# A change to a kernel

A Trainium2 kernel in Tile. Each change is traced through the code before it is run; then its result is given, and at the end why.

## The inputs

From the reference program:

~~~python
D_MODEL = 1024
BATCH = 1
SEQ = 512
DEPTH = 1
GRID_W = 64
CTX_LEN = 256
EPS = 1e-6
MLA_HEADS = 8
MLA_NOPE = 64
MLA_ROPE = 32
MLA_V_HEAD = 64
MLA_Q_LORA = 384
MLA_KV_LORA = 256
MLA_WIDTH = MLA_HEADS * MLA_V_HEAD
MLA_SCALE = (MLA_NOPE + MLA_ROPE) ** -0.5
ROPE_AXIS_DIM = MLA_ROPE // 2
ROPE_THETA = 10000.0
Q_BLOCK = 128
GLA_HEADS = 4
GLA_HEAD_K = 128
GLA_HEAD_V = 128
GLA_KEY = GLA_HEADS * GLA_HEAD_K
GLA_VALUE = GLA_HEADS * GLA_HEAD_V
GLA_QSCALE = GLA_HEAD_K ** -0.5
GATE_RANK = 16
GATE_NORM = 16.0
GLA_CHUNK = 64
D_FF = 2816
CONV_W = 3
IN_SPLITS = (MLA_Q_LORA, MLA_KV_LORA, MLA_ROPE, GLA_KEY, GLA_KEY, GLA_VALUE, GLA_VALUE, 2 * GATE_RANK, 2 * D_MODEL)
IN_COLS = sum(IN_SPLITS)
kernel_name = "hybrid_mla_gla_convglu_dit"
_drawn_inputs = setup_inputs
def setup_inputs(seed: int = 0) -> dict:
    key = jax.random.key(seed)
    ks = jax.random.split(key, 24)
    f32 = jnp.float32
    def normal(k, shape, s=1.0):
        return s * jax.random.normal(k, shape, f32)
    def dense(k, shape, fan_in, gain=1.0):
        return normal(k, shape, gain * fan_in ** -0.5)
    def norm_gain(k, shape):
        return 1.0 + normal(k, shape, 0.05)
    return {
        "x": normal(ks[0], (BATCH, SEQ, D_MODEL)),
        "c": normal(ks[1], (BATCH, D_MODEL)),
        "ctx": normal(ks[2], (BATCH, CTX_LEN, D_MODEL)),
        "c_ctx": normal(ks[3], (D_MODEL,)),
        "w_ada": dense(ks[4], (DEPTH, D_MODEL, 6 * D_MODEL), D_MODEL, 0.5),
        "b_ada": normal(ks[5], (DEPTH, 6 * D_MODEL), 0.01),
        "norm1_g": norm_gain(ks[6], (DEPTH, D_MODEL)),
        "w_in": dense(ks[7], (DEPTH, D_MODEL, IN_COLS), D_MODEL),
        "q_norm_g": norm_gain(ks[8], (DEPTH, MLA_Q_LORA)),
        "w_uq": dense(ks[9], (DEPTH, MLA_Q_LORA, MLA_HEADS * (MLA_NOPE + MLA_ROPE)), MLA_Q_LORA),
        "kv_norm_g": norm_gain(ks[10], (DEPTH, MLA_KV_LORA)),
        "w_ukv": dense(ks[11], (DEPTH, MLA_KV_LORA, MLA_HEADS * (MLA_NOPE + MLA_V_HEAD)), MLA_KV_LORA),
        "gla_w_decay": dense(ks[12], (DEPTH, 2, GATE_RANK, GLA_KEY), GATE_RANK),
        "gla_b_decay": normal(ks[13], (DEPTH, 2, GLA_KEY), 0.1),
        "gla_norm_g": norm_gain(ks[14], (DEPTH, GLA_HEAD_V)),
        "w_br_mla": dense(ks[15], (DEPTH, MLA_WIDTH, D_MODEL), MLA_WIDTH),
        "w_br_gla": dense(ks[16], (DEPTH, GLA_VALUE, D_MODEL), GLA_VALUE),
        "w_out": dense(ks[17], (DEPTH, D_MODEL, D_MODEL), D_MODEL),
        "norm2_g": norm_gain(ks[18], (DEPTH, D_MODEL)),
        "w_up": dense(ks[19], (DEPTH, D_MODEL, 2 * D_FF), D_MODEL),
        "conv_w": dense(ks[20], (DEPTH, CONV_W, CONV_W, D_FF), CONV_W * CONV_W),
        "conv_b": normal(ks[21], (DEPTH, D_FF), 0.01),
        "w_down": dense(ks[22], (DEPTH, D_FF, D_MODEL), D_FF),
        "final_g": norm_gain(ks[23], (D_MODEL,)),
    }
def setup_inputs(seed=0):
    import zlib
    import numpy as np
    out = dict(_drawn_inputs(seed))
    spreads = {}
    factors = {'ctx': 3.775,
     'c_ctx': 3.183,
     'b_ada': 5.415,
     'norm1_g': 4.866,
     'q_norm_g': 8.0,
     'w_uq': 4.111,
     'kv_norm_g': 8.0,
     'gla_w_decay': 3.211,
     'gla_b_decay': 8.0,
     'gla_norm_g': 8.0,
     'norm2_g': 3.533,
     'conv_b': 43.178}
    for name, (base, spread) in spreads.items():
        noise = np.random.default_rng([zlib.crc32(name.encode()), seed]).standard_normal(out[name].shape)
        drawn = base * np.exp(spread * noise) if base else spread * noise
        out[name] = jnp.asarray(drawn.astype(out[name].dtype))
    for name, factor in factors.items():
        out[name] = (out[name] * factor).astype(out[name].dtype)
    return out
~~~

## The kernel

This version passes the check below. Parts that the changes do not touch are left out, as marked.

~~~python
from contextlib import ExitStack
import numpy as np
import concourse.bass as bass
import concourse.tile as tile
from concourse import mybir
from concourse._compat import with_exitstack
F32 = mybir.dt.float32
F32R = mybir.dt.float32r
I32 = mybir.dt.int32
AF = mybir.ActivationFunctionType
ALU = mybir.AluOpType
AX = mybir.AxisListType
T = 512
C = 256
D = 1024
KT = 8
NH = 8
# ... lines 18 to 23 stand in the diff
CQ, CKV, CKR, CGQ, CGK, CGV, CGR, CLOW, CGA, CGB = (
    0, 384, 640, 672, 1184, 1696, 2208, 2720, 2752, 3776)
ROWS = [("c", 8), ("c_ctx", 8), ("norm1_g", 8), ("b_ada", 48), ("q_norm_g", 3), ("kv_norm_g", 2),
        ("gla_norm_g", 1), ("gla_b_decay", 8), ("norm2_g", 8), ("conv_b", 22)]
ROW0 = {}
_r = 0
for _n, _k in ROWS:
    ROW0[_n] = _r
    _r += _k
NROWS = _r
NROW1 = ROW0["q_norm_g"]
def _constants():
# ... lines 36 to 46 left out
    ac = (t % 64).astype(np.float32)[:, None] * inv
    cos = np.concatenate([np.cos(ar), np.cos(ar), np.cos(ac), np.cos(ac)], 1).astype(np.float32)
    sin = np.concatenate([-np.sin(ar), np.sin(ar), -np.sin(ac), np.sin(ac)], 1).astype(np.float32)
# ... lines 50 to 58 left out
def block_kernel(ctx: ExitStack, tc: tile.TileContext, p, out):
    nc = tc.nc
    pinned, behind = set(), {}
    class Engine:
        def __init__(self, name, eng):
            self.name, self.eng = name, eng
        def __getattr__(self, op):
            fn = getattr(self.eng, op)
# ... lines 67 to 73 left out
    V, A, G, PE, SY = (Engine("V", nc.vector), Engine("A", nc.scalar), Engine("G", nc.gpsimd),
                       Engine("PE", nc.tensor), Engine("SY", nc.sync))
    cnt = [0]
    def tl(pool, shape, dt, tag, bufs=None):
        cnt[0] += 1
        kw = {} if bufs is None else {"bufs": bufs}
        return pool.tile(shape, dt, name=f"{tag}_{cnt[0]}", tag=tag, **kw)
    cpool = ctx.enter_context(tc.tile_pool(name="cpool", bufs=1))
    small = ctx.enter_context(tc.tile_pool(name="small", bufs=2))
    s4 = ctx.enter_context(tc.tile_pool(name="s4", bufs=30))
    st = ctx.enter_context(tc.tile_pool(name="st", bufs=4))
    psp = ctx.enter_context(tc.tile_pool(name="psp", bufs=4, space=bass.MemoryType.PSUM))
    A.preload_act_table_set("natural_log_exp_and_others")
    def pb():
        return tl(psp, [128, 512], F32, "pb", 4)
    def p2():
        return tl(psp, [128, 1024], F32, "p2", 2)
    def S4(shape, dt=F32R):
        return tl(s4, shape, dt, "s4")
    def S4f():
        return S4([128, 1024], F32)
    def sm(n, tag, bufs=2):
        return tl(small, [128, n], F32, tag, bufs)
    def raw_tile():
        return tl(st, [128, 1024], F32, "raw", 3)
# ... lines 99 to 102 left out
    def tt(eng, out_, a, b, op):
        return eng.tensor_tensor(out=out_, in0=a, in1=b, op=op)
    def sub(eng, out_, a, b):
        eng.tensor_tensor(out=out_, in0=a, in1=b, op=ALU.subtract)
    def split(hi, lo, src, eng=None):
        A.copy(hi, src)
        sub(eng or G, lo, src, f(hi))
    def mm3(o, sh, sl, mh, ml, first, last):
        PE.matmul(o, lhsT=sh, rhs=mh, start=first, stop=False)
        PE.matmul(o, lhsT=sh, rhs=ml, start=False, stop=False)
        return PE.matmul(o, lhsT=sl, rhs=mh, start=False, stop=last)
    def mm(o, a, b, first=True, last=True):
        PE.matmul(o, lhsT=a, rhs=b, start=first, stop=last)
    def k3(t_, k, n):
        return t_[:, 0:k * n].rearrange("p (k n) -> p k n", k=k)
    def grp(ap, a):
        return ap.rearrange("p (a b) -> p a b", a=a)
    def rep(ap, a):
        return ap.rearrange("p (a b) -> p a b", a=1).broadcast_to([ap.shape[0], a, ap.shape[1]])
    def each(ap, n):
        return ap.rearrange("p (a b) -> p a b", b=1).broadcast_to([ap.shape[0], ap.shape[1], n])
    def rstd(ss, n, inv_n):
        v, r, t = sm(n, f"rv{n}"), sm(n, f"rr{n}"), sm(n, f"rt{n}")
        V.tensor_scalar(out=v, in0=ss, scalar1=inv_n, scalar2=EPS, op0=ALU.mult, op1=ALU.add)
        V.tensor_scalar(out=r.bitcast(I32), in0=v.bitcast(I32), scalar1=-0.5, scalar2=1597463007.0,
                        op0=ALU.mult, op1=ALU.add)
        V.tensor_scalar(out=v, in0=v, scalar1=-0.5, scalar2=None, op0=ALU.mult)
        for _ in range(3):
            if n == 1:
                V.tensor_scalar(out=t, in0=r, scalar1=r, scalar2=v, op0=ALU.mult, op1=ALU.mult)
                V.tensor_scalar(out=r, in0=t, scalar1=1.5, scalar2=r, op0=ALU.add, op1=ALU.mult)
            else:
                tt(V, t, r, r, ALU.mult)
                tt(V, t, t, v, ALU.mult)
                V.scalar_tensor_tensor(out=r, in0=t, scalar=1.5, in1=r, op0=ALU.add, op1=ALU.mult)
        return r
    def rstd_exp(ss, n, inv_n, v=None):
        r, t = sm(n, f"rr{n}"), sm(n, f"rt{n}")
        if v is None:
            v = sm(n, f"rv{n}")
            V.tensor_scalar(out=v, in0=ss, scalar1=-0.5 * inv_n, scalar2=-0.5 * EPS, op0=ALU.mult, op1=ALU.add)
        A.activation(r, v, AF.Ln, scale=-2.0)
        A.activation(r, r, AF.Exp, scale=-0.5)
        if n == 1:
            V.tensor_scalar(out=t, in0=r, scalar1=r, scalar2=v, op0=ALU.mult, op1=ALU.mult)
            V.tensor_scalar(out=r, in0=t, scalar1=1.5, scalar2=r, op0=ALU.add, op1=ALU.mult)
        else:
            tt(V, t, r, r, ALU.mult)
            tt(V, t, t, v, ALU.mult)
            V.scalar_tensor_tensor(out=r, in0=t, scalar=1.5, in1=r, op0=ALU.add, op1=ALU.mult)
# ... lines 153 to 156 left out
    w_brm, w_brg, w_out, w_up, w_down = (view("w_br_mla"), view("w_br_gla"), view("w_out"), view("w_up"),
# ... lines 158 to 163 left out
    def split_w(r, n=1024, eng=None):
        h, l = whl()
        split(h[:, 0:n], l[:, 0:n], r[:, 0:n], eng)
        return h, l
# ... lines 168 to 210 left out
    def mod_small(acc, dst, add_cols, mul_cols):
        ps = pb()
# ... lines 213 to 228 left out
    def mod_bcast(acc, dst):
        ps = pb()
# ... lines 231 to 233 left out
    def mod_begin(tile_, acc=None):
# ... lines 235 to 248 left out
    def proj(w, ps, tokens=lat, n=512):
        wh, wl = k3(w[0], 8, 128), k3(w[1], 8, 128)
        for k in range(KT):
            h_, l_ = tokens(k)
# ... lines 253 to 261 left out
    with tc.tile_pool(name="e1", bufs=1) as e1:
# ... lines 263 to 273 left out
        def load_rows(eng, name, k):
            src = p[name]
            if name == "c_ctx":
                src = src.rearrange("(a b) -> a b", b=128)
            elif name == "gla_b_decay":
                src = src[0].rearrange("x (a b) -> (x a) b", b=128)
            else:
                src = src.rearrange("x (a b) -> (x a) b", b=128)
            r0 = ROW0[name]
            eng.dma_start(out=pk[r0:r0 + k, :] if r0 < NROW1 else pk2[r0 - NROW1:r0 - NROW1 + k, :], in_=src)
# ... lines 284 to 291 left out
        def load_x(t):
            xs[t] = S4([128, 1024], F32)
            src = p["x"][0, t * 128:(t + 1) * 128, :] if t < 4 else p["ctx"][0, (t - 4) * 128:(t - 3) * 128, :]
# ... lines 295 to 317 left out
        def split_wq(k):
            r3 = grp(wq_raw[k], 8)
            h_, l_ = whl()
# ... lines 321 to 334 left out
        def load_misc():
            src = k3(raw_tile(), 8, 128)
# ... lines 337 to 360 left out
        def decay_weights():
# ... lines 362 to 364 left out
            for d in range(2):
                yield
                rw = slice(64 * d, 64 * d + 16)
                G.tensor_copy(wd2[rw, 0, :], r[rw, 0:512])
                yield
                sub(G, wd2[rw, 1, :], r[rw, 0:512], f(wd2[rw, 0, :]))
                for n in range(3):
                    SY.dma_start(out=f(wst)[64 * d + 16 * n:64 * d + 16 * n + 16, 512 * d:512 * d + 512],
# ... lines 373 to 384 left out
        two, single = [p2(), p2()], [pb() for _ in range(4)]
# ... lines 386 to 400 left out
        def factors(j, rows):
            mm(mp[:, 0:4], rows, sel)
            V.tensor_scalar(out=shc[:, j, :], in0=mp[:, 0:2], scalar1=col("b_ada", j), scalar2=None, op0=ALU.add)
            V.tensor_scalar(out=scc[:, j, :], in0=mp[:, 2:4], scalar1=b1sc[:, j:j + 1], scalar2=col("norm1_g", j),
                            op0=ALU.add, op1=ALU.mult)
# ... lines 406 to 412 left out
        def modulated(j, ctx_, t0, n, tp):
# ... lines 414 to 416 left out
            h_, l_ = cxt(j) if ctx_ else lat(j, t0 * 128, n * 128)
            V.tensor_copy(h_, ht[:, 0:128 * n])
            sub(V, l_, ht[:, 0:128 * n], f(h_))
        def kv_w(j, k):
            return [kvw[j // 4][i][:, j % 4, k * 128:(k + 1) * 128] for i in range(2)]
        def kv_latents(j, a, b):
            h_, l_ = lat(j, a, b - a)
            for k in range(2):
                mm3(kb_[k][:, a:b], *kv_w(j, k), h_, l_, j == 0 and a == 0, j == 7)
        def q_latents(j, a, b, k0=0, k1=3):
            h_, l_ = lat(j, a, b - a)
            for k in range(k0, k1):
                ws = slice(k * 128, (k + 1) * 128)
                mm3(qb_[k][:, a:b], wj[j][0][:, ws], wj[j][1][:, ws], h_, l_, j == 0 and a == 0, j == 7)
        def fill(ps, n, width=256):
            for _ in range(n):
                mm(ps[:, 0:width], filler[:, 0:128], filler[:, 0:width])
        pinned |= {"PE", "V", "A", "G", "SY"}
        for name, k in ROWS[0:4]:
            load_rows(A, name, k)
        SY.dma_start(out=cst[:, 0:132], in_=p["consts"][:, 0:132])
# ... lines 438 to 453 left out
        A.activation(se, cc, AF.Exp, scale=-1.0)
        V.tensor_scalar(out=se, in0=se, scalar1=1.0, scalar2=None, op0=ALU.add)
        V.reciprocal(sc_, se)
        tt(V, csilu, cc[:, 0:8], sc_[:, 0:8], ALU.mult)
        V.tensor_copy(cstat[0][:, :, 0], csilu)
        tt(V, cstat[0][:, :, 1], cc[:, 8:16], sc_[:, 8:16], ALU.mult)
        G.tensor_copy(cstat[1][:, :, 2:4], cstat[0][:, :, 0:2])
# ... lines 461 to 464 left out
        for dst, j in ((b1sc, 8), (b2sc, 32)):
            V.tensor_scalar(out=dst, in0=pcol[:, ROW0["b_ada"] + j:ROW0["b_ada"] + j + 8], scalar1=1.0, scalar2=None,
                            op0=ALU.add)
# ... lines 468 to 489 left out
        tp = columns(1, 0, 0, 4)
        kv_latents(0, 256, 512)
        factors(1, rows)
        normalised(3, 256, 1024)
        split_latents(1)
        modulated(1, 0, 0, 4, tp)
        q_latents(0, 256, 512)
        load_ada(2)
        load_w(2)
        load_ada(3)
        load_w(3)
# ... lines 501 to 509 stand in the diff
                load_ada(5)
                load_w(5)
                load_x(4)
                load_x(5)
                SY.dma_start(out=cst[:, 132:NCONST], in_=p["consts"][:, 132:NCONST])
            elif j == 3:
                load_ada(6)
                load_w(6)
                load_ada(7)
                load_w(7)
            elif j == 4:
                for k in range(2):
                    load_wq(k)
                SY.dma_start(out=qtab, in_=p["consts"][:, NCONST:NCONST + 512])
                SY.dma_start(out=kcos[0:64, :], in_=p["consts"][0:64, NCONST + 512:NCONST + 1024])
                SY.dma_start(out=ksin[0:64, :], in_=p["consts"][64:128, NCONST + 512:NCONST + 1024])
                mraw_.append(load_misc())
# ... lines 527 to 534 left out
        for j in range(1, 8):
# ... lines 536 to 542 left out
            elif j == 7:
# ... lines 544 to 564 left out
            if j == 3:
                for _ in range(2):
                    cTh.append(S4([128, 4, 256]))
                    cTl.append(S4([128, 4, 256]))
            elif j == 4:
                rx[2] = rstd_exp(ssc, 2, 1.0 / D)
            elif j == 6:
                split_wq(0)
        pinned.discard("SY")
        def spread(ps, r_, n):
            for t in range(n):
                mm(ps[:, t * 128:(t + 1) * 128], r_[:, t:t + 1].broadcast_to([128, 128]), ident)
# ... lines 577 to 580 left out
        def scaled(v, ss, width):
            V.tensor_scalar(out=v, in0=ss, scalar1=-0.5 / width, scalar2=-0.5 * EPS, op0=ALU.mult, op1=ALU.add)
        kvLh, kvLl, kvC = S4([128, 2, 512]), S4([128, 2, 512]), S4([128, 4, 256])
        def kvl(k, t=None):
            if t is None:
# ... lines 586 to 591 left out
        def misc(i, k0=0, k1=KT):
            tokens, n = ((lat, 512), (cxt, 256))[i]
            for k in range(k0, k1):
                h_, l_ = tokens(k)
                mm3(mps[i], mwh[:, k, :], mwl[:, k, :], h_, l_, k == 0, k == 7)
        def misc_out(i):
            n = (512, 256)[i]
            for d in range(2):
                src = mps[i][64 + 32 * d:96 + 32 * d, :]
                hi = lfs[64 * d:64 * d + 32, 512 * i:512 * i + n]
                A.copy(hi, src)
                sub(V, lfs[64 * d + 32:64 * d + 64, 512 * i:512 * i + n], src, f(hi))
        VV = [S4([128, 1024]) for _ in range(6)]
# ... lines 605 to 608 left out
        def q_mm(h, qp):
            for k in range(3):
                mm3(qp, wqh[k][:, h, :], wql[k][:, h, :], qch[k], qcl[k], k == 0, k == 2)
        def q_table(qp):
            X = tl(e1, [128, 512], F32, "X", 1)
            tt(V, X, qp, qtab, ALU.mult)
            return X
        def q_parts(h, X):
            q2 = S4([128, 2, 512])
            A.copy(q2[:, 0, :], X)
            sub(G if h else V, q2[:, 1, :], X, f(q2[:, 0, :]))
# ... lines 620 to 625 left out
        def keys(pr):
            kp = wide()
            kps[0] = kp
            for (a, b, n) in ((0, 512, 0), (512, 768, 1)):
                for k in range(2):
                    ws = slice(k * 512 + pr * 128, k * 512 + (pr + 1) * 128)
                    mh, ml = kvl(k)[n]
                    mm3(kp[:, a:b], wkv[0][0][:, ws], wkv[0][1][:, ws], mh, ml, k == 0, k == 1)
        def key_parts(i):
            kp = kps[0][64 * i:64 * i + 64, 0:768]
            A.copy(kTh[i][0:64, :], kp)
            sub(V, kTl[i][0:64, :], kp, f(kTh[i][0:64, :]))
        def values(t, ps):
            for k in range(2):
                sh, sl = kvl(k, t)
                mm3(ps, sh, sl, *[w[:, k * 512:(k + 1) * 512] for w in wkv[1]], k == 0, k == 1)
        def values_out(t, ps):
            v4 = VV[t].rearrange("p (r b d) -> p r b d", r=4, b=4)
            p4 = ps.rearrange("p (r i d) -> p r i d", r=4, i=2)
# ... lines 645 to 647 left out
        def scores(h, n):
            i, q2 = h % 2, q2s[h]
            cs = slice(n * 128, (n + 1) * 128)
# ... lines 651 to 677 left out
        def turned(h, s):
            half, kk = divmod(s, 3)
# ... lines 680 to 688 left out
        def weighed(h, s, po, x2_):
            half, kk = divmod(s, 3)
# ... lines 691 to 717 left out
        def between(h, s):
# ... lines 719 to 758 left out
            if h == 7:
                gla_v(*gla_fill[s])
                for _ in range(2 if s else 0):
# ... lines 762 to 766 left out
        qA, qB, qC = S4([128, 2, 512]), S4([128, 2, 512]), S4([128, 2, 512])
# ... lines 768 to 777 left out
        def ctx_latents(a, b):
            for j in range(a, b):
                h_, l_ = cxt(j)
                mm3(cb_[0], *kv_w(j, 0), h_, l_, j == 0, False)
                mm3(cb_[1], *kv_w(j, 1), h_, l_, False, j == 7)
        sk, sq = [EK() for _ in range(2)], []
# ... lines 784 to 790 left out
        sq.append(EK())
# ... lines 792 to 796 left out
        for k in (1, 2):
            sq.append(EK())
            A.activation(sq[k][:, 0:512], qb_[k], AF.Square)
            tt(V, sq[0][:, 0:512], sq[0][:, 0:512], sq[k][:, 0:512], ALU.add)
        q_latent(0)
        rb, kn = EP(), [EP(), EP()]
        A.copy(rb[:, 0:512], sums)
        for k in range(2):
# ... lines 805 to 809 left out
            A.copy(kvLh[:, k, :], kn[k][:, 0:512])
        for k in range(2):
            sub(V, kvLl[:, k, :], kn[k][:, 0:512], f(kvLh[:, k, :]))
# ... lines 813 to 824 left out
        A.copy(rb[:, 0:256], sums[:, 0:256])
# ... lines 826 to 830 left out
        tt(V, rot[0:64, 0:512], mps[0][0:64, :], kcos[0:64, :], ALU.mult)
        for a in (0, 32):
            tt(V, rot2[32 - a:64 - a, 0:512], mps[0][a:a + 32, :], ksin[a:a + 32, :], ALU.mult)
# ... lines 834 to 836 left out
        A.copy(kvC[:, 0:2, :], kc[:, 0:512].rearrange("p (k n) -> p k n", k=2))
        tt(V, qtab, qtab, single[0], ALU.mult)
        sub(V, kvC[:, 2:4, :], kc[:, 0:512].rearrange("p (k n) -> p k n", k=2), f(kvC[:, 0:2, :]))
        misc(1)
        q_out(0, two[1][:, 0:512])
        tt(V, rot[0:64, 0:512], rot[0:64, 0:512], rot2[0:64, 0:512], ALU.add)
        keys(0)
        A.copy(rot[0:64, 512:768], mps[1][0:64, :])
        kTh, kTl = [EK(768, F32R), EK(768, F32R)], [EK(768, F32R), EK(768, F32R)]
        A.copy(kTh[0][64:128, :], rot[0:64, :])
        sub(V, kTl[0][64:128, :], rot[0:64, :], f(kTh[0][64:128, :]))
# ... lines 848 to 876 left out
        pinned.discard("G")
# ... lines 878 to 882 left out
                between(h, s)
                weighed(h, s, po, step)
                step = next_
            pend = (h, po)
        pinned -= {"V", "A"}
        heads_out(*pend)
        gla_v(2)
    def sigmoid(dst, ps):
        A.activation(dst, ps, AF.Exp, scale=-1.0)
        A.activation(dst, dst, AF.Ln, bias=1.0)
        return A.activation(dst, dst, AF.Exp, scale=-1.0)
# ... lines 894 to 900 stand in the diff
        G.memset(smask, 1.0)
        G.memset(grp(smask, 4)[:, :, 0:1], 0.0)
        pinned.discard("G")
        one_c = ones[:, 0:1].broadcast_to([128, 256])
        def E2(tag, n, bufs):
            return tl(eg, [128, 2, n], F32, tag, bufs)
        def w2():
            return tl(eg, [128, 512], F32, "w2", 2)
        key_end = [None]
        def proj_kq(h):
            wk = split_w(load_cols(w_in, CGK + h * 128))
            kp = p2()
# ... lines 913 to 915 left out
            A.copy(gk, kp[:, 0:768])
            wq = split_w(load_cols(w_in, CGQ + h * 128))
            qp = pb()
# ... lines 919 to 922 left out
        def decay(h):
            zp, zc = p2(), [pb(), pb()]
# ... lines 925 to 931 left out
            for t1, t2, z in ((T1, T2, z2), (C1, C2, c2)):
                for d in range(2):
                    bd = col("gla_b_decay", 4 * d + h)
                    A.activation(t1[:, d, :], z[d], AF.Abs, bias=bd)
                    V.tensor_scalar(out=t2[:, d, :], in0=z[d], scalar1=bd, scalar2=0.0, op0=ALU.add, op1=ALU.min)
                A.activation(t1, t1, AF.Exp, scale=-1.0)
                A.activation(t1, t1, AF.Ln, bias=1.0)
                sub(V, t2, t2, t1)
            for t1, t2, m in ((T1, T2, smask), (C1, C2, one_c)):
                V.tensor_tensor_scan(out=t1[:, 0, :], data0=m, data1=t2[:, 0, :], initial=0.0, op0=ALU.mult, op1=ALU.add)
                V.tensor_tensor_scan(out=t1[:, 1, :][:, ::-1], data0=m, data1=t2[:, 1, :][:, ::-1], initial=0.0,
                                     op0=ALU.mult, op1=ALU.add)
            ml = tl(small, [128, 3, 8], F32, "ml", 2)
            for d, (mi, la, tot) in enumerate(((63, 127, 255), (64, 0, 0))):
                B4 = grp(T1[:, d, :], 4)
                V.tensor_copy(ml[:, 0, 4 * d:4 * d + 4], B4[:, :, mi])
                V.tensor_copy(ml[:, 1, 4 * d:4 * d + 4], B4[:, :, la])
                sub(V, grp(T2[:, d, :], 4), B4, B4[:, :, mi:mi + 1].broadcast_to([128, 4, 128]))
                V.tensor_scalar(out=C2[:, d, :], in0=C1[:, d, :], scalar1=C1[:, d, tot:tot + 1], scalar2=-1.0,
                                op0=ALU.subtract, op1=ALU.mult)
            sub(V, ml[:, 2, :], ml[:, 1, :], ml[:, 0, :])
# ... lines 953 to 959 left out
        def apply(kq, dec):
            gk, gq = kq
            T1, T2, C1, C2, ml = dec
            Qp, Qi = S4([128, 2, 512], F32), S4([128, 2, 512], F32)
            tt(G, C1, rep(gk[:, 512:768], 2), C1, ALU.mult)
            tt(V, T2, rep(gk[:, 0:512], 2), T2, ALU.mult)
            tt(V, g8(Qi), g8(T2), each(ml[:, 2, :], 128), ALU.mult)
            tt(V, Qp, rep(gq, 2), T1, ALU.mult)
# ... lines 968 to 971 left out
        def to_tokens(dec, Q):
            T1, T2, C1, C2, ml = dec
            Qp, Qi = Q
            tp, tc_ = p2(), pb()
# ... lines 976 to 978 left out
            V.tensor_copy(C2, grp(tc_, 2))
# ... lines 980 to 982 left out
            A.copy(T1[:, 0, 0:384], tp[:, 0:384])
            A.copy(T1[:, 1, 128:512], tp[:, 640:1024])
            tt(V, g8(Qi), g8(Qp), each(ml[:, 0, :], 128), ALU.mult)
        def states(h, dec):
            T1, T2, C1, C2, ml = dec
            up = p2()
# ... lines 989 to 995 left out
            for d in range(2):
                A.copy(St[:, d, ORDER[d][0], :], up[:, d * 512:d * 512 + 128])
            for n in range(3):
                for d in range(2):
                    t, t_ = ORDER[d][n], ORDER[d][n + 1]
                    V.scalar_tensor_tensor(out=St[:, d, t_, :], in0=St[:, d, t, :], scalar=ml[:, 1, 4 * d + t:4 * d + t + 1],
                                           in1=up[:, d * 512 + (n + 1) * 128:d * 512 + (n + 2) * 128],
                                           op0=ALU.mult, op1=ALU.add)
            return St
        def output(h, dec, Q, St):
            K = dec[1]
            Qp, Qi = Q
            xy = grp(p2(), 4)
            lo_, hi_ = slice(0, 64), slice(64, 128)
            for t in range(4):
                xt = xy[:, t, :]
                c0, c1 = slice(t * 128, t * 128 + 64), slice(t * 128 + 64, t * 128 + 128)
                cs = slice(t * 128, t * 128 + 128)
                mm(grp(xt[hi_, :], 2)[:, :, lo_], K[:, 1, c1], Qp[:, 1, cs])
                mm(xt[lo_, 64:192], K[:, 0, c0], Qp[:, 0, cs])
# ... lines 1016 to 1018 left out
            tt(V, Am.rearrange("p (t b n) -> p t b n", t=4, b=2),
               xy.rearrange("p t (b u n) -> p t b u n", b=2, u=2)[:, :, :, 0, :],
               twice_diag.rearrange("p (t b n) -> p t b n", t=1, b=2).broadcast_to([128, 4, 2, 64]), ALU.mult)
            for hf in range(2):
                rw = slice(64 * hf, 64 * hf + 64)
                V.copy_predicated(grp(Am, 4)[rw, :, rw], below.bitcast(I32).rearrange("p (a b) -> p a b", a=1)[rw]
                                  .broadcast_to([64, 4, 64]), xy[rw, :, 64:128])
            op = pb()
            for t in range(4):
                cs = slice(t * 128, (t + 1) * 128)
                mm(op[:, cs], Qi[:, 0, cs], St[:, 0, t, :], True, False)
                mm(op[:, cs], Qi[:, 1, cs], St[:, 1, t, :], False, False)
                mm(op[:, cs], Am[:, cs], vh(h, t), False, True)
# ... lines 1032 to 1034 left out
            V.tensor_reduce(out=so, in_=grp(on, 4), op=ALU.add, axis=AX.X)
            ro = rstd_exp(so, 4, 1.0 / 128)
            tt(V, grp(on, 4), grp(op, 4), each(ro, 128), ALU.mult)
            return on
        def gate(h):
            wr = split_w(load_cols(w_in, CGR + h * 128))
            rp = pb()
# ... lines 1042 to 1044 left out
            tt(V, gr, rp, gr, ALU.mult)
            return gr
        def gate_out(h, on, gr):
            tp = pb()
            for t in range(4):
                cs = slice(t * 128, (t + 1) * 128)
                PE.transpose(tp[:, cs], on[:, cs], ident)
            V.scalar_tensor_tensor(out=gr, in0=tp, scalar=col("gla_norm_g", 0), in1=gr, op0=ALU.mult, op1=ALU.mult)
            yT[h] = S4([128, 2, 512])
            split(yT[h][:, 0, :], yT[h][:, 1, :], gr, V)
        def merge_mla(j):
            wga = split_w(load_cols(w_in, CGA + j * 128))
            ga = pb()
# ... lines 1058 to 1060 left out
            wbm = split_w(load_cols(w_brm, j * 128, k1=4), 512)
            bm = pb()
            for k in range(4):
                mm3(bm, k3(wbm[0], 4, 128)[:, k, :], k3(wbm[1], 4, 128)[:, k, :], oT[k][:, 0, :], oT[k][:, 1, :], k == 0,
                    k == 3)
            if j % 2 == 0:
                m1[j // 2] = S4([128, 2, 512], F32)
            tt(V, m1[j // 2][:, j % 2, :], bm, sg, ALU.mult)
        dec = decay(0)
        for t in range(3, 6):
            gla_v(t)
            if t > 3:
                mod_begin(S4f)
# ... lines 1074 to 1080 left out
        for h in range(GH):
# ... lines 1082 to 1087 left out
                with tc.issue_after(key_end[0].ins):
                    mod_end()
            else:
                merge_mla(2 * h)
                mod_end()
                mod_begin(S4f)
                merge_mla(2 * h + 1)
            gate_out(h, on, gr)
            if h + 1 < GH:
                Q = apply(kq, dec)
                gr = gate(h + 1)
                to_tokens(dec, Q)
# ... lines 1100 to 1106 stand in the diff
    mg = [None] * 8
    wo = []
    def load_wo(k, tile_=raw_tile):
        r = tile_()
        SY.dma_start(out=r, in_=w_out[:, k, :])
        h_, l_ = S4([128, 1024]), S4([128, 1024])
        split(h_, l_, r, V if k in (5, 7) else G)
        wo.append((h_, l_))
    def up_weights(i):
        return split_w(load_cols(w_up, FF + i * 128)), split_w(load_cols(w_up, i * 128))
    def up_mm(w, ps, a, b):
        for w_, p_ in zip(w, ps):
            wh, wl = k3(w_[0], 8, 128), k3(w_[1], 8, 128)
            for k in range(KT):
                mm3(p_[:, a:b], wh[:, k, :], wl[:, k, :], h2h[k // 2][:, k % 2, a:b], h2l[k // 2][:, k % 2, a:b],
                    k == 0, k == 7)
    with tc.tile_pool(name="emg", bufs=1) as em_:
        def merge_weights(j):
            return (split_w(load_cols(w_in, CGB + j * 128)), split_w(load_cols(w_brg, j * 128, k1=4), 512))
        def mraw():
            return tl(em_, [128, 1024], F32, "xn", 3)
        gsum = p2()
        ahead = merge_weights(0)
        for j in range(8):
            wgb, wbg = ahead
            gb = pb()
# ... lines 1133 to 1135 left out
            bg = pb()
            for k in range(4):
                bg_ = mm3(bg, k3(wbg[0], 4, 128)[:, k, :], k3(wbg[1], 4, 128)[:, k, :], yT[k][:, 0, :], yT[k][:, 1, :], k == 0,
# ... lines 1139 to 1141 left out
            tt(V, sg, bg, sg, ALU.mult)
            tt(V, sg, sg, m1[j // 2][:, j % 2, :], ALU.add)
            mg[j] = S4([128, 2, 512])
            split(mg[j][:, 0, :], mg[j][:, 1, :], sg, V)
# ... lines 1146 to 1149 left out
            with tc.issue_after(load[0].ins):
                if j < 4:
                    mod_part(2048 + j * 256, gsum[:, j * 256:j * 256 + 256], mraw)
                elif j == 4:
                    mod_begin(mraw, p2()[:, 0:256])
            if j == 6:
                m_, gh, gl = mp_tile(), *[tl(em_, [128, 1024], F32R, "xn", 3) for _ in range(2)]
                with tc.issue_after(si.ins):
                    A.copy(m_, begun[7])
                    A.copy(gh, gsum)
                sub(V, gl, gsum, f(gh))
            elif j == 7:
                with tc.issue_after(bg_.ins):
                    mod_fin(7, m_)
                    gp = p2()
                    for half in range(2):
                        hs = slice(half * 512, (half + 1) * 512)
                        total(gp[:, hs], gh[:, hs], gl[:, hs])
                        tt(V, gt1[:, hs], gt1[:, hs], gp[:, hs], ALU.add)
        for k in range(4, 8):
            load_wo(k)
        h2h = [S4([128, 2, 512]) for _ in range(4)]
        h2l = [S4([128, 2, 512]) for _ in range(4)]
        def w_out_norm(t):
            cs = slice(t * 128, (t + 1) * 128)
            mp = p2()
            for k in range(8):
                for half in range(2):
                    hs = slice(half * 512, (half + 1) * 512)
                    mm3(mp[:, hs], mg[k][:, 0, cs], mg[k][:, 1, cs], wo[k][0][:, hs], wo[k][1][:, hs], k == 0, k == 7)
            xn = mraw()
            for half in range(2):
                hs = slice(half * 512, (half + 1) * 512)
                tt(V, xn[:, hs], mp[:, hs], gt1[:, hs], ALU.mult)
# ... lines 1184 to 1189 stand in the diff
        def transposed(t, xn):
            cs = slice(t * 128, (t + 1) * 128)
            for kk in range(2):
                tp = pb()
                for k in range(4):
                    PE.transpose(tp[:, k * 128:(k + 1) * 128], xn[:, (4 * kk + k) * 128:(4 * kk + k + 1) * 128], ident)
                ht = tl(em_, [128, 4, 128], F32, "ht2", 2)
                for k in range(4):
                    kt = 4 * kk + k
                    V.tensor_scalar(out=ht[:, k, :], in0=tp[:, k * 128:(k + 1) * 128], scalar1=modsc2[:, kt:kt + 1],
                                    scalar2=modsh2[:, kt:kt + 1], op0=ALU.mult, op1=ALU.add)
                for k in range(2):
                    split(h2h[2 * kk + k][:, :, cs], h2l[2 * kk + k][:, :, cs], ht[:, 2 * k:2 * k + 2, :], V)
# ... lines 1203 to 1209 left out
        z0 = p2()
        ps0 = [(z0[:, 0:512], z0[:, 512:1024]), (pb(), pb())]
        up_mm(w0[0], ps0[0], 0, 256)
        transposed(2, n0)
        up_mm(w0[1], ps0[1], 0, 256)
        transposed(3, n1)
        w0.append([])
        for c0 in (FF + 256, 256):
            h_, l_ = S4([128, 1024]), S4([128, 1024])
            split(h_, l_, load_cols(w_up, c0))
            w0[2].append((h_, l_))
        z0 = p2()
        ps0.append((z0[:, 0:512], z0[:, 512:1024]))
# ... lines 1223 to 1234 stand in the diff
            def cw(dy, dx):
                n = ((dy + 1) * 3 + dx + 1) * NF + i
                return cwT[:, n:n + 1]
            A.activation(ac, gp, AF.Identity, scale=cw(0, 0), bias=col("conv_b", i))
            g3 = gp.rearrange("p (r c) -> p r c", c=64)
            a3 = ac.rearrange("p (r c) -> p r c", c=64)
            for dy in (-1, 0, 1):
                for dx in (-1, 0, 1):
                    if dy == 0 and dx == 0:
                        continue
                    r0, r1 = max(0, -dy), 8 - max(0, dy)
                    c0, c1 = max(0, -dx), 64 - max(0, dx)
# ... lines 1247 to 1256 stand in the diff
            w = up_weights(i)
            if i in (4, 8, 12, 16):
                part = mod_part(5120 + (i - 4) * 64, mp_tile(), raw_tile)
            ps = (pb(), pb())
            up_mm(w, ps, 0, 512)
# ... lines 1262 to 1301 stand in the diff
                for half in range(2):
                    for n in range(NL):
                        down(NF - NL + n, t, half, wl_[n])
            for i, (a, b) in enumerate(parts):
                if not last:
                    residual(t, a, b, acc[t][i])
                elif i == 0:
                    for n in range(NL):
                        down(NF - NL + n, t, 0, wl_[n])
                    residual(t, a, b, acc[t][0])
                elif i == 1:
# ... lines 1313 to 1319 stand in the diff
                    for n in range(NL):
                        hd, w = hid[NF - NL + n], wl_[n]
                        mm3(rest, hd[:, 0, cs], hd[:, 1, cs], w[0][:, a:b], w[1][:, a:b], n == 0, n == NL - 1)
                    residual(t, a, b, rest)
                if last and i == 2:
                    V.scalar_tensor_tensor(out=o_t[:, a:b], in0=x2[t][:, a:b], scalar=1.0, in1=x2[t][:, a:b], op0=ALU.mult,
                                           op1=ALU.mult, accum_out=ss[:, i:i + 1])
                else:
                    A.activation(o_t[:, a:b], x2[t][:, a:b], AF.Square, accum_out=ss[:, i:i + 1])
                if not last or i == 0:
                    tt(G, x2[t][:, a:b], x2[t][:, a:b], fg[:, a:b], ALU.mult)
            s1 = sm(1, "ssg")
            tt(V, s1, ss[:, 0:1], ss[:, 1:2], ALU.add)
            if last:
                V.tensor_scalar(out=s1, in0=s1, scalar1=-0.5 / D, scalar2=-0.5 * EPS, op0=ALU.mult, op1=ALU.add)
                v = sm(1, "rv1")
                V.scalar_tensor_tensor(out=v, in0=ss[:, 2:3], scalar=-0.5 / D, in1=s1, op0=ALU.mult, op1=ALU.add)
# ... lines 1337 to 1339 left out
            for i in range(2):
                hs = slice(512 * i, 512 * i + 512)
                if last and i == 1:
                    V.scalar_tensor_tensor(out=x2[t][:, hs], in0=x2[t][:, hs], scalar=r2, in1=fg[:, hs], op0=ALU.mult,
                                           op1=ALU.mult)
                elif t == 2:
                    V.tensor_scalar(out=x2[t][:, hs], in0=x2[t][:, hs], scalar1=r2, scalar2=None, op0=ALU.mult)
                else:
                    A.activation(x2[t][:, hs], x2[t][:, hs], AF.Copy, scale=r2)
                (A if last and i == 0 else SY).dma_start(out=out[0, t * 128:(t + 1) * 128, hs], in_=x2[t][:, hs])
TC_KW = {"schedule_with_timeline_sim": True}
_INS = ["x", "c", "ctx", "c_ctx", "w_ada", "b_ada", "norm1_g", "w_in", "q_norm_g", "w_uq", "kv_norm_g", "w_ukv",
        "gla_w_decay", "gla_b_decay", "gla_norm_g", "w_br_mla", "w_br_gla", "w_out", "norm2_g", "w_up", "conv_w",
        "conv_b", "w_down", "final_g"]
# ... lines 1354 to 1360 stand in the diff
        arrays[f"in_{name}_dram"] = a
        args[name] = nc.dram_tensor(f"in_{name}_dram", a.shape, mybir.dt.from_np(a.dtype), kind="ExternalInput").ap()
    out = nc.dram_tensor("out_0_dram", (1, T, D), F32, kind="ExternalOutput").ap()
    with tile.TileContext(nc, **TC_KW) as tc:
        block_kernel(tc, args, out)
    r = run_bass_kernel_spmd(nc, [arrays], core_ids=[0])
    return r.results[0]["out_0_dram"]
~~~

## The check

Each version is built for the chip and then run in the instruction-level simulator with its race detector on. The run must end, and the outputs must be finite and agree with the reference within bounds. A version can fail by a data race, a semaphore race, a deadlock, NaN or inf, wrong values, a read of memory that it has not written, or a refusal by the build. The simulator fills memory that was never written with NaN and refuses most reads of bytes that still belong to an earlier tile. Tile gives a tile its slot at its first write; tiles of one tag take their slots in the order in which the code first writes them, while other ready work may be reordered; a deadlock over slots is found when the kernel is built.

## Change 1, to the kernel above

~~~diff
--- before.py
+++ after.py
@@ -18,6 +18,8 @@
 GH = 4
 FF = 2816
 NF = FF // 128
+NL = 4
+NP = (NF - NL) // 2
 EPS = 1e-6
 ATT_SCALE = 96.0 ** -0.5
 GQ_SCALE = 128.0 ** -0.5
@@ -501,9 +503,9 @@
         def extra_loads(j):
             if j == 1:
                 for name, k in ROWS[4:]:
-                    load_rows(G, name, k)
+                    load_rows(A, name, k)
                 for (dst, a, b) in ((pw[:, 0, :], 0, 128), (pw[0:70, 1, :], 128, 198)):
-                    G.dma_start(out=dst, in_=p["conv_w"][0].rearrange("a b (c d) -> (a b c) d", d=128)[a:b])
+                    A.dma_start(out=dst, in_=p["conv_w"][0].rearrange("a b (c d) -> (a b c) d", d=128)[a:b])
                 load_ada(4)
                 load_w(4)
             elif j == 2:
@@ -894,7 +896,7 @@
     yT = [None] * GH
     m1 = [None] * 4
     gt1 = S4([128, 1024], F32)
-    G.dma_start(out=gt1, in_=p["b_ada"][0:1, 2048:3072].broadcast_to([128, 1024]))
+    SY.dma_start(out=gt1, in_=p["b_ada"][0:1, 2048:3072].broadcast_to([128, 1024]))
     with tc.tile_pool(name="egl", bufs=1) as eg:
         smask = LF[:, 768:1024].bitcast(mybir.dt.bfloat16)
         pinned.add("G")
@@ -1100,7 +1102,11 @@
                 mod_begin(S4f)
                 merge_mla(2 * h + 1)
     behind.clear()
-    emf = ctx.enter_context(tc.tile_pool(name="emf", bufs=1))
+    hbm = ctx.enter_context(tc.tile_pool(name="hbm", bufs=1, space=bass.MemoryType.DRAM))
+    x2_ = [tl(hbm, [128, 1024], F32, f"x2_{t}") for t in range(4)]
+    sums_ = [tl(hbm, [128, 2048], F32, f"ws_{i}") for i in range(NP)]
+    emf_ = tc.tile_pool(name="emf", bufs=1)
+    emf = emf_.__enter__()
     x2 = [tl(emf, [128, 1024], F32, f"x2{t}") for t in range(4)]
     for t in range(4):
         SY.dma_start(out=x2[t], in_=p["x"][0, t * 128:(t + 1) * 128, :])
@@ -1184,6 +1190,7 @@
                 tt(V, x2[t][:, hs], x2[t][:, hs], xn[:, hs], ALU.add)
             s2 = sm(1, "s2")
             A.activation(xn, x2[t], AF.Square, accum_out=s2)
+            A.dma_start(out=x2_[t], in_=x2[t])
             r2 = rstd_exp(s2, 1, 1.0 / D)
             V.tensor_scalar(out=xn, in0=x2[t], scalar1=r2, scalar2=None, op0=ALU.mult)
             return xn
@@ -1223,12 +1230,12 @@
         up_mm(w0[2], ps0[2], 0, 256)
         for i in range(3):
             up_mm(w0[i], ps0[i], 256, 512)
+    emf_.__exit__(None, None, None)
+    kept = ctx.enter_context(tc.tile_pool(name="kept", bufs=1))
+    gt2 = tl(kept, [128, 1024], F32, "gt2")
+    SY.dma_start(out=gt2, in_=p["b_ada"][0:1, 5120:6144].broadcast_to([128, 1024]))
+    first, second, hid, gelu, edge = [], [], {}, [], [None]
     with tc.tile_pool(name="eff", bufs=1) as ef:
-        fg = tl(ef, [128, 1024], F32, "fg")
-        gt2 = tl(ef, [128, 1024], F32, "gt2")
-        G.dma_start(out=gt2, in_=p["b_ada"][0:1, 5120:6144].broadcast_to([128, 1024]))
-        G.dma_start(out=fg, in_=p["final_g"].rearrange("(a b) -> a b", a=1).broadcast_to([128, 1024]))
-        hid, gelu = [], []
         def up_out(i, ps):
             gp, vp = ps
             ac = tl(ef, [128, 512], F32, "ac", 2)
@@ -1247,10 +1254,34 @@
                     V.scalar_tensor_tensor(out=a3[:, r0:r1, c0:c1], in0=g3[:, r0 + dy:r1 + dy, c0 + dx:c1 + dx],
                                            scalar=cw(dy, dx), in1=a3[:, r0:r1, c0:c1], op0=ALU.mult, op1=ALU.add)
             gelu.append(A.activation(ac, ac, AF.Gelu))
-            tt(V, ac, vp, ac, ALU.mult)
-            hd = S4([128, 2, 512])
-            split(hd[:, 0, :], hd[:, 1, :], ac, V)
-            hid.append(hd)
+            if i >= 2 * NP:
+                tt(V, ac, vp, ac, ALU.mult)
+                hid[i] = S4([128, 2, 512])
+                split(hid[i][:, 0, :], hid[i][:, 1, :], ac, V)
+            elif i % 2 == 0:
+                edge[0] = tl(ef, [128, 1280], F32, "edge", 1)
+                z = grp(edge[0], 5)
+                tt(V, z[:, 0::4, :], grp(vp, 2), grp(ac, 2), ALU.mult)
+                sub(V, z[:, 2, :], z[:, 0, :], z[:, 4, :])
+            else:
+                z = grp(edge[0], 5)
+                second.append(tl(kept, [128, 768], F32, "second", NP))
+                q = grp(second[-1], 3)
+                tt(V, q[:, 0::2, :], grp(vp, 2), grp(ac, 2), ALU.mult)
+                tt(V, z[:, 1, :], z[:, 4, :], q[:, 2, :], ALU.add)
+                sub(V, z[:, 3, :], z[:, 1, :], z[:, 0, :])
+                sub(V, q[:, 1, :], q[:, 0, :], z[:, 3, :])
+                first.append((S4([128, 1024]), S4([128, 1024])))
+                split(*first[-1], edge[0][:, 0:1024], V)
+        def weight_sums(n):
+            r = tl(ef, [128, 2048], F32, "ws", 1)
+            b11, b12, b21, b22 = [r[:, 512 * x:512 * x + 512] for x in range(4)]
+            SY.dma_start(out=r.rearrange("p (k n) -> p k n", k=2), in_=w_down[:, 2 * n:2 * n + 2, :])
+            sub(V, b11, b12, b11)
+            sub(V, b12, b22, b12)
+            sub(G, b22, b22, b11)
+            sub(G, b21, b21, b22)
+            return r
         for i in range(3):
             up_out(i, ps0[i])
         for i in range(3, NF):
@@ -1262,40 +1293,119 @@
             up_out(i, ps)
             if i in (5, 9, 13, 17):
                 mod_bcast(part, gt2[:, (i - 5) * 64:(i - 1) * 64])
-        acc = []
-        for t in range(4):
-            if t < 2:
-                z = p2()
-                acc.append([z[:, 0:512], z[:, 512:1024]])
-            else:
-                acc.append([pb(), pb()])
-        def down(k, t, half, w, a=0, n=512):
-            cs, hs = slice(t * 128, (t + 1) * 128), slice(half * 512 + a, half * 512 + a + n)
-            mm3(acc[t][half][:, a:a + n], hid[k][:, 0, cs], hid[k][:, 1, cs], w[0][:, hs], w[1][:, hs], k == 0,
-                k == NF - 1)
+            if i % 2 and (i - 3) // 2 < NP:
+                n = (i - 3) // 2
+                SY.dma_start(out=sums_[n], in_=weight_sums(n))
+    with tc.tile_pool(name="edn", bufs=1) as ed:
+        raws = [0]
+        def raw_():
+            raws[0] += 1
+            return tl(ed, [128, 1024], F32, "rawd", 4) if raws[0] % 2 else raw_tile()
+        def product(ps, hl, c, w, b, start, stop):
+            for t in range(2):
+                cs, bs = slice(c + t * 128, c + t * 128 + 128), slice(b, b + 512)
+                mm3(ps[t], hl[0][:, cs], hl[1][:, cs], w[0][:, bs], w[1][:, bs], start, stop)
+        def halves(z):
+            return [z[:, 0:512], z[:, 512:1024]]
         def load_down(k):
-            r = raw_tile()
+            r = raw_()
             SY.dma_start(out=r, in_=w_down[:, k, :])
             tt(V, r, r, gt2, ALU.mult)
             return r
-        NL = 4
+        p1, p6, p7, p5 = halves(p2()), halves(p2()), [pb(), pb()], [pb(), pb()]
         wl_ = []
         with tc.issue_after(gelu[-1].ins):
             A.preload_act_table_set("natural_log_exp_and_others")
-        for k in range(NF - NL):
-            if k in (8, 10, 12, 14):
-                r = load_down(NF - NL + k // 2 - 4)
+        for n in range(NP):
+            r = raw_()
+            SY.dma_start(out=r[:, 0:512], in_=w_down[:, 2 * n, 0:512])
+            SY.dma_start(out=r[:, 512:1024], in_=sums_[n][:, 1536:2048])
+            wa = split_w(r, eng=V)
+            r = raw_()
+            SY.dma_start(out=r, in_=sums_[n][:, 0:1024])
+            wb = split_w(r, eng=V)
+            a, z = n == 0, n == NP - 1
+            product(p1, first[n], 0, wa, 0, a, z)
+            product(p6, first[n], 768, wa, 512, a, z)
+            product(p7, first[n], 512, wb, 512, a, z)
+            product(p5, first[n], 256, wb, 0, a, z)
+            if n in (2, 4, 6, 8):
+                r = load_down(NF - NL + n // 2 - 1)
                 wl_.append((S4([128, 1024]), S4([128, 1024])))
                 split(*wl_[-1], r)
-            w = split_w(load_down(k))
-            for t in range(4):
-                for half in range(2):
-                    down(k, t, half, w)
+        u1, u2, u7, c22 = halves(S4f()), halves(S4f()), halves(S4f()), halves(S4f())
+        for t in range(2):
+            A.copy(u1[t], p1[t])
+        for t in range(2):
+            tt(V, u2[t], p6[t], u1[t], ALU.add)
+        for t in range(2):
+            tt(V, u7[t], p7[t], u2[t], ALU.add)
+        for t in range(2):
+            tt(V, c22[t], p5[t], u7[t], ALU.add)
+            tt(V, u2[t], p5[t], u2[t], ALU.add)
+        p2_, p4, p3 = halves(p2()), [pb(), pb()], [pb(), pb()]
+        t4 = [None]
+        def back_weights(n):
+            r = raw_()
+            SY.dma_start(out=r, in_=w_down[:, 2 * n + 1, :])
+            w = split_w(r, eng=V)
+            if n % 2 == 0:
+                k = min(2, NP - n)
+                r = raw_()
+                for i in range(k):
+                    SY.dma_start(out=r[:, 512 * i:512 * i + 512], in_=sums_[n + i][:, 1024:1536])
+                t4[0] = split_w(r, 512 * k, V)
+            h_, l_ = S4([128, 768]), S4([128, 768])
+            split(h_, l_, second[n], V)
+            return w, t4[0], (h_, l_)
+        def back(n, which, w):
+            z = n == NP - 1
+            for x in which:
+                if x == 2:
+                    product(p2_, w[2], 0, w[0], 0, n == 0, z)
+                elif x == 4:
+                    product(p4, w[2], 512, w[1], n % 2 * 512, n == 0, z)
+                else:
+                    product(p3, w[2], 256, w[0], 512, n == 0, z)
+        x2 = [S4f() for _ in range(4)]
+        for t in (2, 3, 0, 1):
+            SY.dma_start(out=x2[t], in_=x2_[t])
+        fg = S4f()
+        SY.dma_start(out=fg, in_=p["final_g"].rearrange("(a b) -> a b", a=1).broadcast_to([128, 1024]))
+        bw = []
+        for n in range(NP):
+            bw.append(back_weights(n))
+            if n < NP - 2:
+                back(n, (2, 4, 3), bw[n])
+        for x in (2, 4, 3):
+            for n in (NP - 2, NP - 1):
+                back(n, (x,), bw[n])
+        def gated(t, half, src, plus):
+            hs = slice(512 * half, 512 * half + 512)
+            if src is not None:
+                tt(V, plus, src, plus, ALU.add)
+            tt(V, plus, plus, gt2[:, hs], ALU.mult)
+            tt(V, x2[t][:, hs], x2[t][:, hs], plus, ALU.add)
+        for t in range(2):
+            gated(2 + t, 1, None, c22[t])
+        for t in range(2):
+            gated(t, 0, p2_[t], u1[t])
+        for t in range(2):
+            gated(2 + t, 0, p4[t], u7[t])
+        for t in range(2):
+            gated(t, 1, p3[t], u2[t])
+        acc = []
+        for t in range(4):
+            acc.append(halves(p2()) if t < 2 else [pb(), pb()])
+        def down(k, t, half, w, a=0, n=512):
+            cs, hs = slice(t * 128, (t + 1) * 128), slice(half * 512 + a, half * 512 + a + n)
+            mm3(acc[t][half][:, a:a + n], hid[k][:, 0, cs], hid[k][:, 1, cs], w[0][:, hs], w[1][:, hs], k == NF - NL,
+                k == NF - 1)
         def residual(t, a, b, ps):
             tt(V, x2[t][:, a:b], x2[t][:, a:b], ps, ALU.add)
         for t in range(4):
             last = t == 3
-            o_t = tl(ef, [128, 1024], F32, "ot", 2)
+            o_t = S4f()
             parts = [(0, 512), (512, 768), (768, 1024)] if last else [(0, 512), (512, 1024)]
             ss = sm(len(parts), f"ssf{len(parts)}")
             if not last:
@@ -1313,7 +1423,6 @@
                     for n in range(NL):
                         down(NF - NL + n, t, 1, wl_[n], 0, 256)
                     residual(t, a, b, acc[t][1][:, 0:256])
-                    residual(t, 768, 1024, acc[t][1][:, 256:512])
                 else:
                     cs = slice(t * 128, (t + 1) * 128)
                     rest = pb()[:, 0:256]
@@ -1354,7 +1463,7 @@
 def kernel(**inputs):
     import concourse.bacc as bacc
     from concourse.bass_utils import run_bass_kernel_spmd
-    nc = bacc.Bacc("TRN2", target_bir_lowering=False, num_devices=1)
+    nc = bacc.Bacc("TRN2", target_bir_lowering=False, num_devices=1, dynamic_dma_scratch_size=1024)
     arrays, args = {}, {}
     for name in _INS + ["consts"]:
         a = _constants() if name == "consts" else np.ascontiguousarray(inputs[name])
~~~

### Trace

1. Diff, hunk by hunk.
   - Constants: `NL = 4`, `NP = (22 - 4) // 2 = 9`.
   - `extra_loads(1)`: row and `conv_w` loads move from G to A.
   - The `gt1` load moves from G to SY.
   - New DRAM pool `hbm` with `x2_` (4 tiles) and `sums_` (9 tiles); `emf` is now entered by hand.
   - `w_out_norm`: each `x2[t]` is saved to `x2_[t]`.
   - `emf` exits early. Pool `kept` holds `gt2` and nine `second` tiles. `fg` and `ot` leave `eff`.
   - `up_out`: pairs are combined into `first` and `second`. `weight_sums` is new.
   - Down projection: seven block products over 18 k-tiles, then the last four k-tiles as before.
   - The `residual(t, 768, 1024, ...)` line is dropped.
   - `dynamic_dma_scratch_size=1024`.

2. Token-side combinations. Even i writes `z[:, 0::4, :]`, groups 0 and 4 of five: z0 = A11 (tokens 0:256) and z4 = A21 (tokens 256:512). Then z2 = A11-A21 = S3. Odd i writes q0 = A12 and q2 = A22, then z1 = A21+A22 = S1, z3 = S1-A11 = S2, q1 = A12-S2 = S4. The split takes columns 0:1024, so `first` = [A11, S1, S3, S2] and `second` = [A12, S4, A22]. Every one of these columns is written first. Trips: i=0,1 form pair 0; i=2 from `ps0` meets i=3 in the loop; i=16,17 form pair 8. i=18..21 go to `hid[18..21]`. `edge` has one buffer, refilled at each even i after the odd i's split was emitted, so Tile can order the reuse.

3. Weight side. `r` holds [B11, B12, B21, B22] from k = 2n and 2n+1. In order: b11 = B12-B11 = T1; b12 = B22-B12 = T3; b22 = B22-T1 = T2; b21 = B21-T2 = -T4. Does `sub(V, b12, b22, b12)` see a changed b22? It precedes the G write in code, and Tile keeps that write-after-read order. The G operands are all SBUF, which is legal. `sums_[n]` = [T1, T3, -T4, T2].

4. Is every `sums_[n]` written? The condition `i % 2 and (i - 3) // 2 < NP` gives i=3 → 0, i=11 → 4, i=19 → 8; i=21 gives 9 and is skipped. All nine are written before the `edn` reads, through tracked DRAM tiles. The Trainium skill says that two DMAs are ordered only by the completion semaphore, and Tile generates that wait for a tile dependency.

5. Products. `wa` = [B11, T2], `wb` = [T1, T3]. p1: c=0, b=0 → A11·B11. p6: c=768, b=512 → S2·T2. p7: c=512, wb 512 → S3·T3. p5: c=256, wb 0 → S1·T1. Second pass: p2_ = A12·B21; p4 = A22·(-T4), at column `n % 2 * 512` of `t4`; p3 = S4·B22. `t4` loads two sums at even n. At n=8 `k = min(2, 1) = 1` and the index is 0, so only written columns are read.

6. Recombination. u1 = P1; u2 = P6+P1; u7 = P7+u2; c22 = P5+u7; u2 += P5. Is the old u2 read by u7 before it is overwritten? Yes: the u7 loop stands earlier. Outputs: C11 = p2_+u1 to tokens 0,1 half 0; C21 = p4+u7 (the minus sits in -T4) to tokens 2,3 half 0; C12 = p3+u2 to tokens 0,1 half 1; C22 to tokens 2,3 half 1. Each V instruction has at most one PSUM tensor input, as the Trainium skill's PSUM page requires.

7. Gate. `gated` multiplies by `gt2` once. The last four weights are multiplied in `load_down`, and `residual` adds them ungated. `gt2` is seeded by the SY load and completed by `mod_bcast` at i=5,9,13,17 over columns 0:1024, before either use.

8. PSUM. There are four `pb` banks and two `p2` of two banks: p1 and p6 take both `p2`, p7 and p5 take four `pb`. `start` comes only at n=0, once per own bank, so no group clears another's bits. p2_, p4 and p3 need slots freed by the u-adds, which depend on nothing later. `acc` then takes 4+4 banks. `down` starts at `k == NF - NL` = 18, the first k now accumulated there. `rest` takes a `pb` freed after t=2's residuals.

9. The dropped residual. For t=3, `acc[3][1][:, 256:512]` used to hold the first 18 k-tiles. These now arrive through `gated`. Those columns would not be written by `down(..., 0, 256)`, and `rest` supplies the last four k-tiles. The removal is right and necessary.

10. `s4` slots, 30. At the end of the up loop: `first` 18, `hid` 4, `h2h`/`h2l` 8 = 30; the old version had 22+8 = 30. After pair p the old count of hid tiles was 2p+2, equal to the new. In the first pass, 18+4 plus up to 8 for `wl_` is also 30, with the h2 tiles gone and `first` shrinking. In the second pass: u 4, x2 4, fg 1, hid 4, wl_ 8 = 21, leaving nine for the `second` splits; two pairs at the tail take 4. `o_t` takes at most four more, after the u tiles go.

11. Weight-pair slots from `whl()`. Its definition is left out. `ahead` plus the next `merge_weights`, and `w0[0]` with `w0[1]`, suggest four pairs. Allocation order near the end is w6, t4(6), w7, w8, t4(8). The fifth can take w6's place, since `back(6, ...)` is already emitted (6 < NP-2 = 7). The tail then holds w7, t4(6), w8, t4(8): four. No cycle appears. The `raw_` tiles are each consumed at once.

12. Space. Old late phase: emf 16 + fg 4 + gt2 4 + ac 4 + ot 8 = 36 KiB. New: `kept` 4 + 9·3 = 31, `eff` ac 4 + edge 5 + ws 8 = 17, total 48 KiB; `edn` has 31 + 16 = 47. Growth is 12 KiB. The Trainium skill's SBUF page gives a 16 KiB descriptor scratch; shrinking it to 1 KiB returns 15 KiB if that was the default in force. The growth is covered by 3 KiB.

13. Does a G DMA still need the scratch? Every printed `G.dma_start` is moved, and the HWDGE queues do not use that ring. The moved loads do not accumulate, and the broadcasts only repeat a source. A cast would need GpSimd, by the Trainium skill's DMA page: `gt1`, `gt2` and `fg` are F32; the declarations of `pw` and `pk2` are left out. `load_rows(A, ...)` already filled `pk` that way.

14. `x2` lifetime. `A.dma_start(out=x2_[t], in_=x2[t])` follows both residual adds for all columns. `emf` exits after `emg`, so pools nest properly, and `kept` reuses the bytes behind tracked releases. Reload into `S4f` precedes `gated` in code. Each `x2_[t]` is fully written.

15. Precision. The block sums add a few roundings in fp32, and each product keeps the three-term hi/lo split. The growth should be small against an fp32 reference; the exact bound is not printed.

16. Weighing. Algebra, indices, flags and slots close. The riskiest new access is the read `sums_[n][:, 1536:2048]`, closed by `SY.dma_start(out=sums_[n], in_=weight_sums(n))` for n=0..8. The remaining doubt is unprinted: space outside the pools summed, the `pw` dtype, any hidden G DMA, and the tolerance. The forecast is a pass.

Verdict before the run: it passes the check (chance of passing: 82 in 100).

### Result

The version passed the check.

## Why change 1 passed

A near version read memory that it had not written, or went out of bounds:

~~~text
RuntimeError: Attempt to read data for psum tensor pb_1263_7831 (id: 174) accessed memory that's potentially conflicting with
  - pb_1192_7507 (line 82, id: 168)
~~~

From that version to this one:

~~~diff
--- before.py
+++ after.py
@@ -1424,5 +1424,4 @@
                         down(NF - NL + n, t, 1, wl_[n], 0, 256)
                     residual(t, a, b, acc[t][1][:, 0:256])
-                    residual(t, 768, 1024, acc[t][1][:, 256:512])
                 else:
                     cs = slice(t * 128, (t + 1) * 128)
~~~

The easiest break is t=3, half 1. Before the change every column of `acc[3][1]` held a running sum over the first 18 k-tiles. Now `acc` is allocated after the block products, and `start` comes at `k == NF - NL`, so a column holds something only if a `down` over the last four tiles writes it. For the last t, `down(NF - NL + n, t, 1, wl_[n], 0, 256)` writes only columns 0 to 255. The last four k-tiles of output columns 768 to 1023 go to `rest`, and the first 18 arrive through `gated(2 + t, 1, None, c22[t])`. Nothing writes or reads `acc[3][1][:, 256:512]`.

The near version kept `residual(t, 768, 1024, acc[t][1][:, 256:512])`. That line read the unwritten half of the bank, whose bytes still belonged to an earlier `pb` tile. The message names `pb_1263_7831` against `pb_1192_7507`; the first is likely `acc[3][1]` and the second an earlier tile of the same tag. In the kernel before the change the same read was protected by the full-width `down(k, t, half, w)` over 18 k-tiles.

The deciding rule is the checker's, stated with the task and shown by the message: most reads of bytes that still belong to an earlier tile are refused, this V read among them. On a chip the line would likely add stale partial sums; not run.

The trace in hindsight. The forecast was right. Step 9 decided it: it saw that `down(..., 0, 256)` leaves the upper half unwritten and called the removal "right and necessary", which is the near version's failure. Step 11 rested on the left-out `whl()`, step 12 on a guess that the scratch default is 16 KiB and that the argument counts bytes per partition, step 13 on the unprinted `pw` and `pk2` declarations, and step 15 on an unprinted bound. The pass settles, for build and simulator, the doubts over space, the weight-pair slots, the moved loads and the tolerance. It does not show how much space was spare.

To carry over. When a long accumulation into a PSUM tile is moved elsewhere and the tile is left with only the tail terms, check for every column range still read from it that one of the remaining matmuls writes that range.
